# A change to a kernel

A Trainium2 kernel in raw Bass. Each change is traced through the code before it is run; then its result is given, and at the end why.

## The inputs

From the reference program:

~~~python
D_MODEL = 1024
BATCH = 1
SEQ = 256
DEPTH = 2
EPS = 1e-6
A_HEADS = 8
A_DHEAD = 64
A_QK = A_HEADS * 2 * A_DHEAD
A_V = A_HEADS * 2 * A_DHEAD
Q_BLOCK = 128
M_HEADS = 8
M_DQK = 64
M_DV = 128
M_QK = M_HEADS * M_DQK
M_V = M_HEADS * M_DV
CONV_K = 4
CHUNK = 64
F_BIAS_OFFSET = 3.0
D_FF = 2816
FFN_SCALE = 0.5
SPLIT_SIZES = [A_QK, A_QK, A_V, M_QK, M_QK, M_V, M_V, M_HEADS, M_HEADS, 2 * D_MODEL]
SPLIT_IDX = [int(v) for v in np.cumsum(SPLIT_SIZES)[:-1]]
C_IN = int(sum(SPLIT_SIZES))
HEAD_DIM = 64
D_MIX = D_MODEL
GROUP_W = D_MIX // 4
N_HEADS_A = GROUP_W // HEAD_DIM
N_HEADS_B = GROUP_W // HEAD_DIM
N_GROUPS_C = 4
N_GROUPS_D = 4
MOBA_BLOCK = 256
MOBA_TOPK = 3
QBLOCK = 128
ROPE_THETA = 500000.0
ROPE_DIM = HEAD_DIM // 4
SGU_CHUNK = 128
POOL_WINDOWS = (2, 4, 8, 16)
CONV_WIDTH = 3
DN_ALPHA = (2 * DEPTH) ** 0.25
DN_BETA = (8 * DEPTH) ** -0.25
LN_EPS = 1e-5
IN_SPLITS = tuple(int(s) for s in np.cumsum(IN_SIZES)[:-1])
N_IN = int(sum(IN_SIZES))
def setup_inputs(seed=0):
    out = dict(first_inputs(seed))
    for name, value in second_inputs(seed + 1).items():
        if name != "x":
            out[name + "_2"] = value
    return out
def setup_inputs(seed=0):
    import zlib
    import numpy as np
    out = dict(_drawn_inputs(seed))
    spreads = {}
    factors = {'attn_lam_q2': 3.079,
     'conv_b': 2.716,
     'igate_b': 64.0,
     'gate_b': 8.0,
     'b_forget_2': 64.0,
     'sgu_ln_g_2': 8.0,
     'sgu_ln_b_2': 28.806,
     'sgu_b_2': 3.456,
     'pool_scale_2': 2.921,
     'conv_b_2': 6.679}
    for name, (base, spread) in spreads.items():
        noise = np.random.default_rng([zlib.crc32(name.encode()), seed]).standard_normal(out[name].shape)
        drawn = base * np.exp(spread * noise) if base else spread * noise
        out[name] = __import__('jax').numpy.asarray(drawn.astype(out[name].dtype))
    for name, factor in factors.items():
        out[name] = (out[name] * factor).astype(out[name].dtype)
    return out
~~~

## The kernel

This version passes the check below. Parts that the changes do not touch are left out, as marked.

~~~python
import concourse.bass as bass
import math
from concourse import mybir
from contextlib import ExitStack
F32 = mybir.dt.float32
F32R = mybir.dt.float32r
ALU = mybir.AluOpType
ACT = mybir.ActivationFunctionType
AX = mybir.AxisListType
P = 128
T = 256
QT = T // P
# ... lines 13 to 65 left out
def build(nc, x, consts, gains, params, w_up1, w_down1, w_mix1, w_mix2, w_up2, w_down2, out):
    with ExitStack() as ctx:
        place = [(nc.sbuf_base + 63) // 64 * 64]
        def sb(name, shape, dt=F32, at=None):
            size = 4
            for n in shape[1:]:
                size *= n
            here = place[0] if at is None else at
            if at is None:
                place[0] += (size + 63) // 64 * 64
            return nc.alloc_sbuf_tensor_at(name, shape, dt, offset=here), here + (size + 63) // 64 * 64
        def sem(name):
            return ctx.enter_context(nc.semaphore(name))
        w_raw, _ = sb("w_raw", [P, RAW, KT * P])
        w_hi, _ = sb("w_hi", [P, RING, KT * P], F32R)
        w_lo, _ = sb("w_lo", [P, RING, KT * P], F32R)
        xr, _ = sb("x_residual", [P, KT, T])
        y_at = place[0]
        y, _ = sb("y", [P, KT, T])
        y_tok, _ = sb("y_tok", [P, QT, D], at=y_at)
        h32_at = place[0]
        h32, _ = sb("h32", [P, KT, T])
        y_sqr, _ = sb("y_squares", [P, QT, D], at=h32_at)
        mo_tok, _ = sb("out_gate_tok", [P, QT, D], at=h32_at)
        h_hi, _ = sb("h_hi", [P, KT, T], F32R)
        h_lo, _ = sb("h_lo", [P, KT, T], F32R)
        cst, _ = sb("constants", [P, NC])
        gn, _ = sb("gains", [P, NG])
        par, _ = sb("params", [P, NPAR])
        ssq, _ = sb("post_squares", [P, QT])
        ln_post, _ = sb("post_ln", [P, QT])
        rs_post, _ = sb("post_rstd", [P, QT])
        ln_col, _ = sb("pre_ln", [P, QT])
        rs_col, _ = sb("pre_rstd", [P, QT])
        rs_all, _ = sb("mix_rstd", [P, T + QT])
        ln_all, _ = sb("mix_ln", [P, T + QT])
        ident_r, _ = sb("ident_rounded", [P, P], F32R)
        neg_r, _ = sb("neg_keys_rounded", [P, 3 * P], F32R)
        sel_r, _ = sb("row_select", [64, HEADS], F32R)
        eps1, _ = sb("eps1", [P, 1])
        eps2, _ = sb("eps2", [P, 1])
        ln_half, _ = sb("ln_half", [P, 1])
        wn, _ = sb("attn_norm_scaled", [P, 1])
        lamp, _ = sb("lam_products", [P, 2])
        lame, _ = sb("lam_exp", [P, 2])
        nlam, _ = sb("neg_lam", [P, 2])
        spare, _ = sb("credits", [P, 32])
        region = place[0]
        silu_g, _ = sb("silu_g", [P, 2, T])
        cbuf, _ = sb("conv_tiles", [P, 4, T])
        act32, _ = sb("act32", [P, 2, T])
        act_hi, _ = sb("act_hi", [P, NF, T], F32R)
        act_lo, _ = sb("act_lo", [P, NF, T], F32R)
        end_ffn = place[0]
        place[0] = region
        ya_hi, _ = sb("ya_hi", [P, KT, T], F32R)
        ya_lo, _ = sb("ya_lo", [P, KT, T], F32R)
        region2 = place[0]
        aqk, at = sb("attn_qk", [P, 2 * HEADS, T])
        yms_hi, at = sb("ym_hi", [P, KT, T], F32R, at=region2)
        yms_lo, _ = sb("ym_lo", [P, KT, T], F32R, at=at)
        ym_at = place[0]
        av_tok, _ = sb("attn_v_tok", [P, QT, D])
        ym_tok, _ = sb("ym_tok", [P, QT, D], at=ym_at)
        mv_tok, _ = sb("mlstm_v_tok", [P, QT, HEADS, P + 2])
        rows_at = place[0] + 5 * 1024
        gl_at = place[0]
        gl, _ = sb("gates_merge", [P, 16, T])
        o_n, _ = sb("o_normed", [P, QT, 512], at=gl_at)
        num_at = place[0]
        num, at = sb("mlstm_num", [P, QT, 3, P + 2])
        num_sq, at = sb("mlstm_num_squares", [P, QT, 3, P])
        asm, _ = sb("attn_scores", [P, 2, 2, 3 * P], at=num_at)
        aT, _ = sb("attn_T", [P, 3 * P])
# ... lines 140 to 146 stand in the diff
        e_tok, _ = sb("e_cols", [P, QT, HEADS])
        aden, _ = sb("attn_row_sums", [P, HEADS, 4])
        amx, _ = sb("attn_row_max", [P, 4])
        anm, _ = sb("attn_neg_max", [P, 4])
        nsc, _ = sb("neg_scales", [P, 4])
        qsc, _ = sb("q_scales", [P, QT])
        acf, _ = sb("attn_coeffs", [P, 4])
        o_r0, _ = sb("o_row_scales", [P, 4, QT])
        o_var, _ = sb("o_variance", [P, 4, QT])
        o_rs, _ = sb("o_rstd", [P, 4, QT])
        m_den, _ = sb("mlstm_den", [P, QT, 3])
        m_rec, _ = sb("mlstm_rec", [P, QT, 3])
        m_var, _ = sb("mlstm_var", [P, QT, 3])
        m_rs, _ = sb("mlstm_rs", [P, QT, 3])
        row_i, at = sb("row_i", [HEADS, T], at=rows_at)
        row_fm, _ = sb("row_fm", [HEADS, T], at=rows_at)
        row_f, at = sb("row_f", [HEADS, T], at=at)
        row_abs, at = sb("row_abs", [HEADS, T], at=at)
        row_l1, at = sb("row_l1", [HEADS, T], at=at)
        row_min, at = sb("row_min", [HEADS, T], at=at)
        scan_f, at = sb("scan_f", [HEADS, 2, P + T], at=at)
        scan_m, at = sb("scan_m", [HEADS, 2, P + T], at=at)
        neg_m, _ = sb("row_neg_m", [HEADS, T], at=rows_at - 1024)
        assert at == rows_at + 11 * 1024
        end_mix = place[0]
        place[0] = region2
        qk, _ = sb("qk", [P, 8, T])
        v_tok, _ = sb("v_tok", [P, 4, QT, P])
        vT, _ = sb("vT", [P, 2, T])
        sm, _ = sb("scores", [P, 2, 3 * P])
        nmx, _ = sb("neg_max", [P, 4])
        den, _ = sb("row_sums", [P, 4])
        rden, _ = sb("row_scales", [P, 4])
        mx, _ = sb("row_max", [P, 4])
        ya32, _ = sb("ya32", [P, T])
        gv, _ = sb("gelu_v", [P, 2, T])
        gu, _ = sb("gelu_u", [P, 2 * T])
        c32, _ = sb("c32", [P, 2 * T])
        r8, _ = sb("sgu_rstd", [P, 8])
        m8, _ = sb("sgu_mean", [P, 8])
        v8, _ = sb("sgu_var", [P, 8])
        aT8, _ = sb("attn_T8", [P, 8, 3 * P])
        row2_abs, _ = sb("row2_abs", [4, T])
        row2_l1, _ = sb("row2_l1", [4, T])
        row2_min, _ = sb("row2_min", [4, T])
        scan2, _ = sb("scan2", [4, 2, P + T])
        neg_c, _ = sb("row_neg_c", [4, T])
# ... lines 194 to 201 left out
        pda, _ = sb("pool_a", [P, 2, PAD + T], at=pool_at)
        pdb, _ = sb("pool_b", [P, 2, PAD + T], at=pool_at + 2176 + 64)
        d32, _ = sb("d32", [P, 2, T], at=pool_at + 2 * (2176 + 64))
        place[0] = max(end_ffn, end_mix2)
        acc, _ = sb("acc_squares", [P, T])
        rs, _ = sb("rstd", [P, T])
        lnv, _ = sb("ln_variance", [P, T])
# ... lines 209 to 249 left out
        split_done = sem("split_done")
        unit_done = sem("unit_done")
        consts_in = sem("consts_in")
        ones_in = sem("ones_in")
        gains_in = sem("gains_in")
        x_in = [sem(f"x_in{q}") for q in range(4)]
        par_in = sem("par_in")
        par_free = sem("par_free")
        init = sem("init")
        x_ready = sem("x_ready")
        sq_ready = sem("sq_ready")
        stat_ready = sem("stat_ready")
        rstd_ready = sem("rstd_ready")
        hi_act = sem("hi_act")
        h_split = sem("h_split")
        silu_done = sem("silu_done")
        gated = sem("gated")
        act_rounded = sem("act_rounded")
        act_split = sem("act_split")
        acc_ready = sem("acc_ready")
        feed_hi = sem("feed_hi")
        feed_hi_act = sem("feed_hi_act")
        feed_lo = sem("feed_lo")
        pre_squared = sem("pre_squared")
        pre_summed = sem("pre_summed")
        pre_stat = sem("pre_stat")
        pre_ln = sem("pre_ln_ready")
        pre_rs = sem("pre_rs")
        up_out = sem("up_out")
        gate_silu = sem("gate_silu")
        chunk_gated = sem("chunk_gated")
        chunk_turned = sem("chunk_turned")
        chunk_hi = sem("chunk_hi")
        chunk_split = sem("chunk_split")
        acc_first = sem("acc_first")
        post_rs = sem("post_rs")
        y_half = [sem("y_half0"), sem("y_half1")]
        y_turned = sem("y_turned")
        mix_hi = sem("mix_hi")
        mix_lo = sem("mix_lo")
        out_ready = sem("out_ready")
        act_step = sem("act_step")
        dve_step = sem("dve_step")
        chunk_out = sem("chunk_out")
# ... lines 294 to 300 stand in the diff
        gl_sig = sem("gl_sig")
        gate_w_ready = sem("gate_w_ready")
        rows_taken = sem("rows_taken")
        rows_split = sem("rows_split")
        o_squared = sem("o_squared")
        o_stat = sem("o_stat")
        o_rstd = sem("o_rstd")
        o_scaled = sem("o_scaled")
        ya_turned = sem("ya_turned")
        ya_hi_done = sem("ya_hi_done")
        mlstm_sc = sem("mlstm_sc")
        mlstm_qk = sem("mlstm_qk")
        num_ready = sem("num_ready")
        num_taken = sem("num_taken")
        num_squared = sem("num_squared")
        m_stat = sem("m_stat")
        m_rstd = sem("m_rstd")
        ym_turned = sem("ym_turned")
        ym_hi_done = sem("ym_hi_done")
        nm_cleared = sem("nm_cleared")
        e_ready = sem("e_ready")
        mo_ready = sem("mo_ready")
        qk_silu = sem("qk_silu")
        conv_done = sem("conv_done")
        pads_ready = sem("pads_ready")
        gates_raw = sem("gates_raw")
        gate_act = sem("gate_act")
        gate_vec = sem("gate_vec")
        g_turned = sem("g_turned")
        g_tok_ready = sem("g_tok_ready")
        lam_step = sem("lam_step")
        lam_exp = sem("lam_exp")
        sc_ready = sem("sc_ready")
        sc_masked = sem("sc_masked")
        nmax_ready = sem("nmax_ready")
        p_ready = sem("p_ready")
        comb_ready = sem("comb_ready")
        aT_ready = sem("aT_ready")
        aT_stored = sem("aT_stored")
        o_ready = sem("o_ready")
        ya_split = sem("ya_split")
        mw_ready = sem("mw_ready")
        mp_ready = sem("mp_ready")
# ... lines 344 to 395 left out
        U_QK, U_MQK, U_MO, U_MV, U_GL, U_PA, U_PM, U_OUT = 8, 24, 32, 40, 48, 64, 72, 80
        V_CHUNKS, MO_CHUNKS, MV_CHUNKS = (0, 1), (2, 3), (4, 5)
        TOK_FIRST = (0, 4, U_MO, U_MO + 4, U_MV, U_MV + 4)
# ... lines 399 to 403 left out
        def out_bank(i):
            return bank[i % 3 if i < U_MO else (i + 1) % 3][:, 0:T]
# ... lines 406 to 447 left out
        def _(act):
# ... lines 449 to 456 left out
            def hi_next():
# ... lines 458 to 463 left out
                if u >= RING:
                    act.wait_ge(unit_done, u - RING + 1)
                nc.scalar.activation(w_hi[:, u % RING], w_raw[:, u % RAW], ACT.Copy).then_inc(hi_ready, 1)
# ... lines 467 to 477 left out
            def post_norm(n, last, fd):
                def rstd(t):
                    if t == 0:
                        act.wait_ge(acc_first, n + 1)
                    else:
                        act.wait_ge(unit_done, last + 1)
# ... lines 484 to 492 left out
                    nc.scalar.activation(y_tok[:, t, 0:512], acc_tok[t][:, 0:512], ACT.Copy,
# ... lines 494 to 504 left out
            def ffn(l, w):
                f, n = l * 2 + w, l * 3 + 2 * w
                def silu(c):
                    for t in range(QT):
                        if t == 0:
                            act.wait_ge(up_out, f * CHUNKS + c + 1)
                        else:
                            act.wait_ge(unit_done, ffn_at(l, w) + up_at(c, 3) + 1)
# ... lines 513 to 516 left out
                def chunk_round(c):
                    act.wait_ge(chunk_turned, f * CHUNKS + c + 1)
                    if c > 1:
                        act.wait_ge(unit_done, ffn_at(l, w) + down_at(c - 2, 1) + 1)
                    nc.scalar.activation(act_hi[:, 2 * (c % 2):2 * (c % 2) + 2].rearrange("p a t -> p (a t)"),
                                         turned[c % 2][:], ACT.Copy).then_inc(chunk_hi, 1)
# ... lines 523 to 546 left out
            def mixer(l):
                u0, n = mix_at(l), 3 * l + 1
                n8 = l * HEADS
                def store(c, dst):
                    for t in range(QT):
                        if t == 0:
                            act.wait_ge(chunk_out, l * 6 + c + 1)
                        else:
                            act.wait_ge(unit_done, u0 + TOK_FIRST[c] + 4)
# ... lines 556 to 559 left out
                        nc.scalar.activation(out, src, ACT.Copy, scale=rs_all[:, T + t:T + t + 1]).then_inc(tok_stored, 1)
# ... lines 561 to 581 left out
                def attn_turned(h):
# ... lines 583 to 585 left out
                    nc.scalar.activation(aT[:], bank[3][:, 0:3 * P], ACT.Copy).then_inc(aT_stored, 1)
                def o_take(b):
# ... lines 588 to 590 left out
                    for t in range(QT):
                        nc.scalar.activation(o_n[:, t], side[2 + t][:], ACT.Copy).then_inc(o_squared, 1)
# ... lines 593 to 605 left out
                def conv_base(m):
                    act.wait_ge(mqk_scaled, l * 8 + m + 1)
                    nc.scalar.activation(y[:, m], mqs[:, m % 2], ACT.Identity, scale=p1("conv_w", 3 * 8 + m),
# ... lines 609 to 616 left out
                def take_num(g):
# ... lines 618 to 622 left out
                    for t in range(QT):
                        nc.scalar.activation(num[:, t].rearrange("p h d -> p (h d)")[:, 0:w], side[2 + t][:, 0:w],
                                             ACT.Copy).then_inc(num_taken, 1)
# ... lines 626 to 638 left out
                    for j in range(2):
                        nc.scalar.activation(yms_hi[:, 2 * p + j], bank[3][:, j * T:(j + 1) * T], ACT.Identity,
                                             scale=p1("mlstm_norm", 2 * p + j)).then_inc(ym_hi_done, 1)
                for j in range(8):
                    hi_next()
                act.wait_ge(pre_stat, n + 1)
                nc.scalar.activation(ln_all[:], bank[3][:, 0:T + QT], ACT.Ln, bias=eps1[:]).then_inc(pre_ln, 1)
                act.wait_ge(pre_ln, n + 1)
                nc.scalar.activation(rs_all[:], ln_all[:], ACT.Exp, scale=-0.5).then_inc(pre_rs, 1)
                act.wait_ge(pre_rs, n + 1)
                store(0, lambda t: av_tok[:, t, 0:512])
                store(1, lambda t: av_tok[:, t, 512:D])
                for i in range(U_QK, U_OUT):
                    hi_next()
                    if i == U_QK + 2:
                        lam_exponents()
                    if i == U_QK + 3:
                        gates()
                    if i in YA_TURN:
                        k = YA_TURN.index(i)
                        ya_round(k // 2, k % 2)
                    if i % 2 and 11 <= i <= 25:
                        attn_exp((i - 11) // 2)
                    if i % 2 == 0 and 14 <= i <= 28:
                        attn_turned((i - 14) // 2)
                    if i in (21, 29):
                        o_take((i - 21) // 8)
                    if i in (22, 30):
                        o_rstds((i - 22) // 8)
                    if i == 34:
                        nc.scalar.preload_act_table_set("silu_and_others")
                        act.wait_ge(conv_done, (l + 1) * 8)
                        nc.scalar.activation(y[:], y[:], ACT.Silu).then_inc(qk_silu, 1)
                    if i == 41:
                        act.wait_ge(tok_stored, l * 12 + 8)
                        nc.scalar.activation(mo_tok[:], mo_tok[:], ACT.Sigmoid).then_inc(mo_ready, 1)
                        exp_set()
                    if i == 42:
                        act.wait_ge(g_tok_ready, l + 1)
                        nc.scalar.activation(e_tok[:], tok[:, 2 * HEADS:].rearrange("p (a h) -> p a h", a=QT), ACT.Exp,
                                             scale=-1.0).then_inc(e_ready, 1)
                    if i < U_MQK and i % 2 == 0:
                        act.wait_ge(unit_done, u0 + i + 1)
# ... lines 682 to 693 stand in the diff
                    for c in MV_CHUNKS:
                        if i == TOK_FIRST[c] + 3:
                            store(c, lambda t: mv_tok[:, t, (c - 4) * 4:(c - 3) * 4, 0:P])
                    if i >= U_GL and i % 2 == 0 and i < U_GL + 16:
                        mlstm_exp((i - U_GL) // 2)
                    for g, (a, z) in enumerate(GROUPS):
                        if i == U_GL + 1 + 2 * (z - 1):
                            take_num(g)
                        if i == U_GL + 2 + 2 * (z - 1):
                            mlstm_rstd(g)
                    if i in YM_TURN:
                        ym_round(YM_TURN.index(i))
                    if 65 <= i < 69:
                        for m in range(4 * (i - 65), 4 * (i - 64)):
                            act.wait_ge(gl_scaled, l * 16 + m + 1)
                            nc.scalar.activation(gl[:, m], gl[:, m], ACT.Sigmoid,
                                                 bias=p1("gate_b", m)).then_inc(gl_sig, 1)
                    if i == 70:
                        exp_set()
                    if i >= U_PM:
                        m = i - U_PM
                        act.wait_ge(proj_done, l * 24 + 8 + 2 * (m + 1))
                        nc.scalar.activation(h_hi[:, m], gl[:, m], ACT.Copy).then_inc(mix_hi, 1)
                for i in range(U_OUT, U_MIX - 2):
                    hi_next()
                post_norm(n, u0 + U_MIX - 1, n + 1)
            def layer_norm(l, i, g, b):
                e = l * 2 + i
                for m in range(KT):
                    act.wait_ge(centred, e * KT + m + 1)
                    nc.scalar.activation(h32[:, m], y[:, m], ACT.Square).then_inc(sq_ready, 1)
                act.wait_ge(stat_ready, 2 + 2 * e)
                nc.scalar.activation(lnv[:], side[1][:, 0:T], ACT.Ln, bias=eps2[:]).then_inc(act_step, 1)
                act.wait_ge(act_step, stepped())
                nc.scalar.activation(rs[:], lnv[:], ACT.Exp, scale=-0.5).then_inc(rstd_ready, 1)
                for m in range(KT):
                    act.wait_ge(scaled2, e * KT + m + 1)
                    nc.scalar.activation(xr[:, m], y[:, m], ACT.Identity, bias=g2(l, b, m)).then_inc(out_ready, 1)
                    nc.scalar.activation(h_hi[:, m], y[:, m], ACT.Identity, bias=g2(l, b, m)).then_inc(hi_act, 1)
            def conv_ffn(l):
                u0 = conv_at(l)
                nc.scalar.preload_act_table_set("silu_and_others")
                for i in range(NF):
                    act.wait_ge(gated, l * NF + i + 1)
                    for side_i in range(2):
                        s = 2 * (i % 2) + side_i
                        hi_next()
                        act.wait_ge(unit_done, u0 + 2 * i + side_i + 1)
# ... lines 742 to 750 left out
            def mixer2(l):
                u0 = mix2_at(l)
# ... lines 753 to 779 left out
                def pool_scale():
                    act.wait_ge(d_mixed, l + 1)
                    for ct in range(2):
                        r = nc.scalar.activation(d32[:, ct], side[3][:, ct * T:(ct + 1) * T], ACT.Copy,
                                                 scale=p2("pool_scale", ct))
                    r.then_inc(d_ready, 1)
                def value_hi(j):
                    act.wait_ge(o2_ready, l * 4 + j + 1)
                    nc.scalar.activation(ya_hi[:, j], side[3 if j % 2 == 0 else 0][:, 0:T],
                                         ACT.Copy).then_inc(o2_hi, 1)
                def evict(i):
                    b = o_tile[i % 3]
                    act.wait_ge(unit_done, u0 + i + 1)
# ... lines 793 to 796 left out
                    elif i < V_AQ:
                        r = nc.scalar.activation(pda[:, i - V_DP, PAD:], b, ACT.Copy)
                    elif i < V_AV:
                        r = nc.scalar.activation(qk[:, i - V_AQ], b, ACT.Copy)
                    else:
# ... lines 802 to 804 left out
                        r = nc.scalar.activation(vT[:, n % 2], b, ACT.Copy)
# ... lines 806 to 856 left out
        def _(dve):
# ... lines 858 to 952 left out
            def mixer(l):
                u0, n = mix_at(l), 3 * l + 1
# ... lines 955 to 973 left out
                def scales():
                    rs2 = rs_all[:, T:T + QT]
# ... lines 976 to 978 left out
                def rows():
                    dve.wait_ge(gates_raw, l + 1)
                    dve.wait_ge(lam_exp, l + 1)
                    nc.vector.tensor_tensor(row_i[:], bank[3][0:HEADS, 0:T], rs_all[0:HEADS, 0:T], ALU.mult)
                    nc.vector.tensor_tensor(row_f[:], bank[3][32:32 + HEADS, 0:T], rs_all[32:32 + HEADS, 0:T],
# ... lines 984 to 1067 left out
                def conv(m):
                    src = mqs[:, m % 2]
# ... lines 1070 to 1077 left out
                    r.then_inc(conv_done, 1)
# ... lines 1079 to 1124 left out
                        h = 2 * p + j
                        dve.wait_ge(ym_hi_done, n8 + 2 * p + 2)
                        nc.vector.scalar_tensor_tensor(out=yms_lo[:, h], in0=bank[3][:, j * T:(j + 1) * T],
                                                       scalar=p1("mlstm_norm", h), in1=yms_hi[:, h].bitcast(F32),
                                                       op0=ALU.mult, op1=ALU.subtract).then_inc(ym_split, 1)
                def proj(i):
                    m = i - U_PA
                    dve.wait_ge(gl_sig, l * 16 + m + 1)
                    dve.wait_ge(unit_done, u0 + i + 1)
                    nc.vector.tensor_tensor(gl[:, m], gl[:, m], out_bank(i), ALU.mult).then_inc(proj_done, 1)
                    if i >= U_PM:
                        m = i - U_PM
                        dve.wait_ge(proj_done, l * 24 + 8 + 2 * m + 1)
                        nc.vector.tensor_tensor(gl[:, m], gl[:, m], gl[:, 8 + m], ALU.add).then_inc(proj_done, 1)
                        dve.wait_ge(mix_hi, l * KT + m + 1)
                        nc.vector.tensor_tensor(h_lo[:, m], gl[:, m], h_hi[:, m].bitcast(F32),
                                                ALU.subtract).then_inc(mix_lo, 1)
                prepare()
                for j in range(8):
                    lo_next()
                dve.wait_ge(pre_rs, n + 1)
                scales()
                for i in range(U_QK, U_OUT):
                    if i == U_QK + 2:
                        rows()
                    if i % 2 and 11 <= i <= 25:
                        attn_mask((i - 11) // 2)
                    if i % 2 == 0 and 12 <= i <= 26:
                        attn_combine((i - 12) // 2)
                    if i in (22, 30):
                        o_stats((i - 22) // 8)
                    if 16 <= i < 24:
                        gate_max(i - 16)
                    if i == 25:
                        split_rows()
                    if i == 31:
                        g_tok()
                    if i in YA_TURN:
                        k = YA_TURN.index(i)
                        ya_rest(k // 2, k % 2)
                    lo_next()
                    if i in (22, 30):
                        o_scale((i - 22) // 8)
                    if i < U_MQK and i % 2:
# ... lines 1169 to 1174 stand in the diff
                        mlstm_p((i - U_GL) // 2)
                    for g, (a, z) in enumerate(GROUPS):
                        if i == U_GL + 2 + 2 * (z - 1):
                            mlstm_stats(g)
                        if i == U_GL + 3 + 2 * (z - 1):
                            mlstm_out(g)
                    if i in YM_TURN:
                        ym_rest(YM_TURN.index(i))
                    if U_GL <= i < U_PA:
                        dve.wait_ge(unit_done, u0 + i + 1)
                        nc.vector.tensor_tensor(gl[:, i - U_GL], out_bank(i), rs_all[:, 0:T],
                                                ALU.mult).then_inc(gl_scaled, 1)
                    if U_PA <= i:
                        proj(i)
                for i in range(U_OUT, U_MIX - 2):
                    lo_next()
                post_norm(n, n + 1)
            def add_residual(l, i, m, b):
                z = xr[:, m]
                nc.vector.scalar_tensor_tensor(out=z, in0=z, scalar=ALPHA, in1=b, op0=ALU.mult,
                                               op1=ALU.add).then_inc(z_ready, 1)
                dve.wait_ge(z_ready, l * (2 * KT) + (i * KT + 5) + m)
                dve.wait_ge(acc_ready, (l * 2 + i) * (KT + 1) + 1 + m)
                nc.vector.tensor_tensor(acc[:], acc[:], z, ALU.add).then_inc(acc_ready, 1)
            def layer_norm(l, i, g):
                e = l * 2 + i
                dve.wait_ge(stat_ready, 1 + 2 * e)
                for m in range(KT):
                    nc.vector.tensor_tensor(y[:, m], xr[:, m], stat, ALU.subtract).then_inc(centred, 1)
                dve.wait_ge(rstd_ready, 1 + e)
                def rest(m):
                    dve.wait_ge(hi_act, e * KT + m + 1)
                    nc.vector.tensor_tensor(h_lo[:, m], xr[:, m], h_hi[:, m].bitcast(F32),
                                            ALU.subtract).then_inc(h_split, 1)
                for m in range(KT):
                    nc.vector.scalar_tensor_tensor(out=y[:, m], in0=y[:, m], scalar=g2(l, g, m), in1=rs[:],
                                                   op0=ALU.mult, op1=ALU.mult).then_inc(scaled2, 1)
                    if m > 1:
                        rest(m - 2)
                rest(KT - 2)
                rest(KT - 1)
            def conv_ffn(l):
                u0 = conv_at(l)
                for i in range(NF):
# ... lines 1219 to 1240 left out
                for m in range(KT):
                    for part in range(DOWN_PARTS):
                        lo_next()
                    dve.wait_ge(unit_done, u0 + 2 * NF + DOWN_PARTS * (m + 1))
                    add_residual(l, 1, m, o_tile[m % 4])
                layer_norm(l, 1, "ln2_g")
            def mixer2(l):
                u0 = mix2_at(l)
# ... lines 1249 to 1331 left out
                for i in range(U_MIX2 + NONE):
# ... lines 1333 to 1363 left out
                    if i >= V_OUT:
                        dve.wait_ge(unit_done, u0 + i - NONE + 1)
# ... lines 1366 to 1388 left out
                mixer(l)
                nc.vector.memset(spare[:, 10:11], 0.0).then_inc(par_free, 1)
                ffn(l, 1)
            for l in range(DEPTH):
                dve.wait_ge(par_in, l * 16 + 16 * (DEPTH + 1))
                mixer2(l)
                conv_ffn(l)
        @block.gpsimd
        def _(pool):
            credits = ((silu_done, 2), (gated, 2), (act_split, 2))
            for k, (s, n) in enumerate(credits):
                nc.gpsimd.memset(spare[:, k:k + 1], 0.0).then_inc(s, n)
            def split(src, hi, lo, rounded, n, done):
                nc.gpsimd.tensor_tensor(hi, src, ones_t, ALU.mult).then_inc(rounded, 1)
                pool.wait_ge(rounded, n)
                nc.gpsimd.tensor_tensor(lo, src, hi.bitcast(F32), ALU.subtract).then_inc(done, 1)
            ones_t = ones.unsqueeze(1).to_broadcast([P, 2, P])
            def halves(ap):
                return ap.rearrange("p (a b) -> p a b", a=2)
            def pre_sum(f):
                pool.wait_ge(pre_squared, 2 * f + 2)
                for n in (4, 2, 1):
                    nc.gpsimd.tensor_tensor(h32[:, 0:n], h32[:, 0:n], h32[:, n:2 * n], ALU.add).then_inc(pre_summed, 1)
                    if n > 1:
                        pool.wait_ge(pre_summed, 3 * f + (1 if n == 4 else 2))
            def mixer(l):
                u0 = mix_at(l)
                nc.gpsimd.memset(scan_f[:, :, 0:P], 0.0)
                nc.gpsimd.memset(scan_m[:, :, 0:P], 0.0).then_inc(pads_ready, 1)
                nc.gpsimd.memset(nm[:].bitcast(F32), 0.0)
                nc.gpsimd.memset(mv_tok[:, :, :, P:P + 2], 1.0).then_inc(nm_cleared, 1)
                pool.wait_ge(pads_ready, l + 1)
                n = [l * 22, 1]
                def link(ins):
                    n[1] += 1
                    ins.then_inc(gate_vec, 1)
                    pool.wait_ge(gate_vec, n[0] + n[1])
                pool.wait_ge(gate_act, l * 4 + 4)
                pool.wait_ge(gate_vec, l * 22 + 1)
                link(nc.gpsimd.tensor_tensor(scan_f[:, 0, P:], row_min[:], row_l1[:], ALU.subtract))
                k, at = 1, 0
                while k < T:
                    link(nc.gpsimd.tensor_tensor(scan_f[:, 1 - at, P:], scan_f[:, at, P:],
                                                 scan_f[:, at, P - k:P + T - k], ALU.add))
# ... lines 1433 to 1444 stand in the diff
                    pool.wait_ge(gated, n + 3)
                    split(halves(act32[:, i % 2]), halves(act_hi[:, i]), halves(act_lo[:, i]), act_rounded, n + 1,
                          act_split)
            def mixer2(l):
                nc.gpsimd.tensor_tensor(scan2[:, :, 0:P], ones[0:4].unsqueeze(1).to_broadcast([4, 2, P]),
                                        ones[0:4].unsqueeze(1).to_broadcast([4, 2, P]),
                                        ALU.subtract).then_inc(pads_ready, 1)
                nc.gpsimd.memset(pda[:, :, 0:PAD], 0.0)
                nc.gpsimd.memset(pdb[:, :, 0:PAD], 0.0).then_inc(pool_step, 1)
                w = p2("sgu_w", 0, 4 * P).rearrange("p (g t) -> p g t", g=4)
                nc.gpsimd.tensor_tensor(w, w, mask_cols.unsqueeze(1).to_broadcast([P, 4, P]),
                                        ALU.mult).then_inc(sgu_w_masked, 1)
                pool.wait_ge(sgu_xn, l + 1)
                two = xc[:].rearrange("p (a c) -> p a c", a=2)
                out2 = vn[:].rearrange("p (a c) -> p a c", a=2)
                nc.gpsimd.tensor_tensor(two, two, p2("sgu_g", 0, T).unsqueeze(1).to_broadcast([P, 2, T]),
                                        ALU.mult).then_inc(sgu_step, 1)
                pool.wait_ge(sgu_step, l + 1)
                nc.gpsimd.tensor_tensor(out2, two, p2("sgu_b_ln", 0, T).unsqueeze(1).to_broadcast([P, 2, T]),
                                        ALU.add).then_inc(vn_ready, 1)
                n = [l * 10 + 1]
                def link(ins):
                    n[0] = n[0] + 1
                    ins.then_inc(pool_step, 1)
                    pool.wait_ge(pool_step, n[0])
                pool.wait_ge(m2_evict, l * 18 + V_AQ)
                pool.wait_ge(pool_step, l * 10 + 1)
                def doubled(rows, ct, src, dst, back):
                    link(nc.gpsimd.tensor_tensor(dst[rows, ct, PAD:], src[rows, ct, PAD:],
                                                 src[rows, ct, PAD - back:PAD + T - back], ALU.add))
                everything, upper, lower = slice(0, P), slice(64, P), slice(0, 64)
                link(nc.gpsimd.tensor_tensor(pooled[:], pda[:, :, PAD:],
                                             ones[:, 0:1].unsqueeze(1).to_broadcast([P, 2, T]), ALU.mult))
                doubled(everything, 0, pda, pdb, 1)
                doubled(upper, 0, pdb, pda, 2)
                doubled(everything, 1, pda, pdb, 1)
                doubled(everything, 1, pdb, pda, 2)
                doubled(everything, 1, pda, pdb, 4)
                doubled(upper, 1, pdb, pda, 8)
                inv = cst[:, CC["inv_count"]:CC["inv_count"] + 2 * T].rearrange("p (a t) -> p a t", a=2)
                nc.gpsimd.tensor_tensor(pda[upper, :, PAD:], pda[upper, :, PAD:], inv[upper], ALU.mult)
                link(nc.gpsimd.tensor_tensor(pda[lower, :, PAD:], pdb[lower, :, PAD:], inv[lower], ALU.mult))
                link(nc.gpsimd.tensor_tensor(pooled[:], pda[:, :, PAD:], pooled[:], ALU.subtract))
                pool.wait_ge(c_ready, l + 1)
# ... lines 1489 to 1501 left out
            def second_layer(l):
                pool.wait_ge(consts_in, 16)
                pool.wait_ge(unit_done, mix2_at(l))
# ... lines 1505 to 1508 left out
            for l in range(DEPTH):
# ... lines 1510 to 1512 left out
                pool.wait_ge(unit_done, mix_at(l))
# ... lines 1514 to 1521 left out
        def _(pe):
# ... lines 1523 to 1534 left out
            def model_unit(dst, u, hi, lo, waits=None):
# ... lines 1536 to 1539 left out
                r.then_inc(unit_done, 1)
# ... lines 1541 to 1554 left out
            def tail(n, units, operand, waits):
                for t in range(QT):
                    for i, u in enumerate(units):
# ... lines 1558 to 1562 left out
                        if t == 1:
                            r.then_inc(unit_done, 1)
# ... lines 1565 to 1568 left out
            def ffn(l, w):
                f, n, u0 = l * 2 + w, l * 3 + 2 * w, ffn_at(l, w)
                def up(c, j, t):
                    u = u0 + up_at(c, j)
# ... lines 1573 to 1577 left out
                    if t == 1:
                        r.then_inc(unit_done, 1)
                    elif j == 3:
                        r.then_inc(up_out, 1)
                def both(c, j):
                    unit(u0 + up_at(c, j))
# ... lines 1584 to 1602 left out
                def operand(u):
                    d = u - u0 - U_FFN + NF if u - u0 >= U_FFN - 2 else (u - u0 - 8) // 6 * 2 + (u - u0 - 8) % 6
                    c, j = d // 2, d % 2
                    return act_hi[:, 2 * (c % 2) + j], act_lo[:, 2 * (c % 2) + j]
                def down(c, j):
                    u = u0 + down_at(c, j)
# ... lines 1609 to 1616 left out
                    r.then_inc(unit_done, 1)
                for t in range(QT):
                    for j in range(4):
                        if t == 0:
                            unit(u0 + j)
# ... lines 1622 to 1625 left out
                unit(u0 + up_at(1, 1))
# ... lines 1627 to 1644 left out
                tail(n, (u0 + U_FFN - 3, u0 + U_FFN - 2, u0 + U_FFN - 1), operand,
                     lambda u: pe.wait_ge(chunk_split, (f + 1) * CHUNKS))
            def mixer(l):
                n8, n = l * HEADS, 3 * l + 1
                u0 = mix_at(l)
                wg = par[:, C1["w_gates"]:C1["w_gates"] + KT * 64].rearrange("p (k n) -> p k n", k=KT)
                def chunk(c, j, t):
                    u = u0 + TOK_FIRST[c] + j
# ... lines 1653 to 1657 left out
                    if t == 1:
                        r.then_inc(unit_done, 1)
# ... lines 1660 to 1739 left out
                    nc.tensor.matmul(side[1][:, 0:3 * P], ident_r[:], neg_r[:], start=True, stop=False)
                    nc.tensor.matmul(side[1][:, 0:T], row, nm[:], start=False, stop=False)
                    nc.tensor.matmul(side[1][:, T:3 * P], row, nm[:, P:T], start=False,
                                     stop=True).then_inc(mlstm_sc, 1)
                    nc.tensor.matmul(side[0][:, 0:T], k[:, 0:P], q, start=True, stop=True)
                    nc.tensor.matmul(side[0][:, T:3 * P], k[:, P:T], q[:, P:T], start=True,
                                     stop=True).then_inc(mlstm_qk, 1)
                def mlstm_values(h):
                    pe.wait_ge(mp_ready, n8 + h + 1)
                    for g, (a, z) in enumerate(GROUPS):
                        if h == a:
                            if g == 0:
                                pe.wait_ge(tok_stored, l * 12 + 12)
                                pe.wait_ge(nm_cleared, l + 1)
                                pe.wait_ge(o_squared, l * 8 + 6)
                            else:
                                pe.wait_ge(num_taken, (l * 3 + g) * 2)
                            first = a
                        elif a < h < z:
                            first = a
                    at = (h - first) * (P + 2)
                    c, b = slice(at, at + P + 2), h % 2
                    nc.tensor.matmul(side[2][:, c], mp[:, b, 0:P], mv_tok[:, 0, h], start=True, stop=True)
                    nc.tensor.matmul(side[3][:, c], mp[:, b, P:T], mv_tok[:, 0, h], start=True, stop=False)
                    nc.tensor.matmul(side[3][:, c], mp[:, b, T:], mv_tok[:, 1, h], start=False,
                                     stop=True).then_inc(num_ready, 1)
                def ym_turn(p):
                    pe.wait_ge(ym_ready, n8 + 2 * p + 2)
                    if p == 0:
                        pe.wait_ge(ya_split, l * 4 + 4)
                    else:
                        pe.wait_ge(ym_split, n8 + 2 * p)
                    for j in range(2):
                        for t in range(QT):
                            h = 2 * p + j
                            r = nc.tensor.transpose(bank[3][:, blk(2 * j + t)], ym_tok[:, t, h * P:(h + 1) * P], ident)
                    r.then_inc(ym_turned, 1)
                def waits(i):
                    if i < 9:
                        pass
                    elif i < 11:
                        pe.wait_ge(tok_stored, l * 12 + i - 8)
                    elif i < U_MQK + 3:
# ... lines 1783 to 1789 stand in the diff
                        pe.wait_ge(gl_scaled, l * 16 + i - 3 - U_GL + 1)
                    elif i < U_PM + 3:
                        pe.wait_ge(proj_done, l * 24 + i - 3 - U_PA + 1)
                    else:
# ... lines 1794 to 1802 stand in the diff
                    for j in range(4):
                        if t == 0:
                            unit(u0 + j)
                            if j == 3:
                                turn(n - 1, 1)
                        chunk(0, j, t)
                for j in range(4):
                    unit(u0 + 4 + j)
                    for t in range(QT):
                        chunk(1, j, t)
                for i in range(U_QK, U_OUT):
                    if i == U_QK:
                        stat_rows()
                    if i == U_QK + 2:
                        gates()
                    if i % 2 and 11 <= i <= 25:
                        scores((i - 11) // 2)
                    if i % 2 == 0 and 14 <= i <= 28:
                        turn_a((i - 14) // 2)
                    if i % 2 and 15 <= i <= 29:
                        values((i - 15) // 2)
                    if i in YA_TURN:
                        k = YA_TURN.index(i)
                        ya_turn(k // 2, k % 2)
                    if i == 31:
                        g_tok()
                    if U_GL <= i < U_GL + 16 and i % 2 == 0:
                        mlstm_scores((i - U_GL) // 2)
                    if U_GL <= i < U_GL + 16 and i % 2:
                        mlstm_values((i - U_GL) // 2)
                    if i in YM_TURN:
                        ym_turn(YM_TURN.index(i))
                    u = u0 + i
                    unit(u)
                    if U_MO <= i < U_GL:
                        c, j = 2 + (i - U_MO) // 4, (i - U_MO) % 4
                        for t in range(QT):
                            if j == 0:
                                chunk_waits(c, t)
                            chunk(c, j, t)
                        continue
                    waits(i)
                    if i < U_PA:
                        model_unit(out_bank(i), u, h_hi, h_lo)
                    elif i < U_PM:
                        model_unit(out_bank(i), u, ya_hi, ya_lo,
                                   (lambda k: pe.wait_ge(ya_split, l * 4 + 2 * (k // 4) + 2)) if i == U_PA else None)
                    else:
                        model_unit(out_bank(i), u, yms_hi, yms_lo,
                                   (lambda k: pe.wait_ge(ym_split, n8 + k + 1)) if i == U_PM else None)
                def merged(u):
                    k = u - u0 - U_OUT
                    return h_hi[:, k], h_lo[:, k]
                def arrived(u):
                    pe.wait_ge(mix_lo, l * KT + u - u0 - U_OUT + 1)
                for k in range(KT - 3):
                    u = u0 + U_OUT + k
# ... lines 1860 to 1864 left out
                    r.then_inc(unit_done, 1)
                tail(l * 3 + 1, (u0 + U_MIX - 3, u0 + U_MIX - 2, u0 + U_MIX - 1), merged, arrived)
# ... lines 1867 to 1876 left out
            def conv_ffn(l):
                u0, hb = conv_at(l), l * 2 * KT
                for i in range(2 * NF):
                    u, n = u0 + i, l * 2 * NF + i
# ... lines 1881 to 1884 left out
                u = u0 + 2 * NF
                for m in range(KT):
                    pe.wait_ge(z_ready, l * (2 * KT) + KT + m + 1)
                    pe.wait_ge(conv2_done, (l + 1) * 2 * NF + m % 4 + 1)
                    for part in range(DOWN_PARTS):
# ... lines 1890 to 1895 left out
                        r.then_inc(unit_done, 1)
                        u += 1
                layer_norm(l, 1)
            def mixer2(l):
                u0 = mix2_at(l)
# ... lines 1901 to 1992 left out
                for i in range(U_MIX2 + NONE):
# ... lines 1994 to 2014 left out
                    u = u0 + i - (NONE if i >= V_OUT else 0)
                    s = u % RING
                    unit(u)
                    if i < V_NONE:
# ... lines 2019 to 2026 left out
                        r.then_inc(unit_done, 1)
                        if i == 0:
                            forget()
                    else:
# ... lines 2031 to 2039 left out
                        r.then_inc(unit_done, 1)
# ... lines 2041 to 2199 left out
~~~

## The check

Each version is built for the chip and then run in the instruction-level simulator with its race detector on. The run must end, and the outputs must be finite and agree with the reference within bounds. A version can fail by a data race, a semaphore race, a deadlock, NaN or inf, wrong values, a read of memory that it has not written, or a refusal by the build. The simulator fills memory that was never written with NaN and refuses most reads of bytes that still belong to an earlier tile.

## Change 1, to the kernel above

~~~diff
--- before.py
+++ after.py
@@ -140,7 +140,6 @@
         o_sq, _ = sb("o_squares", [P, QT, 512], at=place[0])
         zw, _ = sb("decay", [P, 3 * P])
         mp, _ = sb("mlstm_p", [P, 2, 3 * P])
-        mqr, _ = sb("conv_raw", [P, 2, T])
         mqs, _ = sb("conv_in", [P, 2, T])
         nm, _ = sb("neg_m_rows", [64, T], F32R)
         tok, _ = sb("gate_cols", [P, 4 * HEADS])
@@ -294,7 +293,6 @@
         tok_stored = sem("tok_stored")
         q_stored = sem("q_stored")
         k_stored = sem("k_stored")
-        mqk_taken = sem("mqk_taken")
         mqk_scaled = sem("mqk_scaled")
         mqk_base = sem("mqk_base")
         gl_scaled = sem("gl_scaled")
@@ -682,12 +680,6 @@
                         nc.scalar.activation(aqk[:, (i - U_QK) // 2], out_bank(i), ACT.Copy).then_inc(q_stored, 1)
                     if U_MQK < i <= U_MQK + 8:
                         conv_base(i - 1 - U_MQK)
-                    if U_MQK <= i < U_MO:
-                        m = i - U_MQK
-                        act.wait_ge(unit_done, u0 + i + 1)
-                        if m > 1:
-                            act.wait_ge(mqk_scaled, l * 8 + m - 1)
-                        nc.scalar.activation(mqr[:, m % 2], out_bank(i), ACT.Copy).then_inc(mqk_taken, 1)
                     for c in MO_CHUNKS:
                         if i == TOK_FIRST[c] + 3:
                             store(c, lambda t: mo_tok[:, t, (c - 2) * 512:(c - 1) * 512])
@@ -1169,6 +1161,13 @@
                         dve.wait_ge(unit_done, u0 + i + 1)
                         nc.vector.tensor_tensor(aqk[:, HEADS + (i - U_QK) // 2], out_bank(i), rs_all[:, 0:T],
                                                 ALU.mult).then_inc(k_stored, 1)
+                    if U_MQK <= i < U_MO:
+                        m = i - U_MQK
+                        dve.wait_ge(unit_done, u0 + i + 1)
+                        if m > 1:
+                            dve.wait_ge(conv_done, l * 8 + m - 1)
+                        nc.vector.tensor_tensor(mqs[:, m % 2], out_bank(i), rs_all[:, 0:T],
+                                                ALU.mult).then_inc(mqk_scaled, 1)
                     if U_MQK < i <= U_MQK + 8:
                         conv(i - 1 - U_MQK)
                     if U_GL <= i < U_GL + 16 and i % 2 == 0:
@@ -1433,12 +1432,6 @@
                     k, at = 2 * k, 1 - at
                 link(nc.gpsimd.tensor_tensor(scan_m[:, 0, P:], row_i[:], scan_f[:, at, P:], ALU.subtract))
                 link(nc.gpsimd.tensor_tensor(row_min[:], row_i[:], scan_f[:, at, P:], ALU.subtract))
-                for m in range(8):
-                    pool.wait_ge(mqk_taken, l * 8 + m + 1)
-                    if m > 1:
-                        pool.wait_ge(conv_done, l * 8 + m - 1)
-                    nc.gpsimd.tensor_tensor(mqs[:, m % 2], mqr[:, m % 2], rs_all[:, 0:T],
-                                            ALU.mult).then_inc(mqk_scaled, 1)
             def conv_ffn(l):
                 for i in range(NF):
                     n = l * NF + i
@@ -1783,7 +1776,7 @@
                         h = (i - 3 - U_QK) // 2
                         pe.wait_ge(k_stored if i % 2 == 0 else q_stored, n8 + h + 1)
                     elif i < U_MO:
-                        pe.wait_ge(mqk_taken, l * 8 + i - 3 - U_MQK + 1)
+                        pe.wait_ge(mqk_scaled, l * 8 + i - 3 - U_MQK + 1)
                     elif i < U_GL + 3:
                         pe.wait_ge(tok_stored, l * 12 + 10 + i - U_GL)
                     elif i < U_PA + 3:
@@ -1794,9 +1787,9 @@
                         pe.wait_ge(proj_done, l * 24 + 8 + 2 * (i - 3 - U_PM) + 1)
                 def chunk_waits(c, t):
                     if c == 2:
-                        pe.wait_ge(mqk_taken, l * 8 + 6 + t)
+                        pe.wait_ge(mqk_scaled, l * 8 + 6 + t)
                     elif c == 3 and t == 0:
-                        pe.wait_ge(mqk_taken, l * 8 + 8)
+                        pe.wait_ge(mqk_scaled, l * 8 + 8)
                     elif c > 2:
                         pe.wait_ge(tok_stored, l * 12 + 2 * c - 2 + t)
                 for t in range(QT):
~~~

### Trace

1. The diff, hunk by hunk.
- Hunk 1 drops the SBUF tensor `mqr` [P, 2, T]; `mqs`, `nm`, `tok` and everything placed after them move down.
- Hunk 2 drops the semaphore `mqk_taken`.
- Hunk 3 drops ScalarE's copy of `out_bank(i)` into `mqr` for i = 24..31, with its waits on `unit_done` and `mqk_scaled`.
- Hunk 4 adds a VectorE multiply of `out_bank(i)` by `rs_all[:, 0:T]` into `mqs[:, m % 2]`, waiting on `unit_done` and `conv_done`, incrementing `mqk_scaled`.
- Hunk 5 drops GpSimd's loop of eight multiplies, with its waits on `mqk_taken` and `conv_done`.
- Hunk 6 makes TensorE's `waits(i)` use `mqk_scaled`.
- Hunk 7 does the same in `chunk_waits` for c = 2 and c = 3.

2. Placement. `mqr` took 2 × 256 × 4 = 2048 bytes per partition. Does an alias shift onto something live? `rows_at`, `gl_at` and `num_at` are fixed before `mqr`. `o_sq` is placed `at=place[0]` just before `zw` and spans 2 × 512 × 4 = 4096 bytes. `zw` takes 1536 and `mp` 3072, together 4608, so `o_sq` ends inside `mp` and never reaches `mqs`. `end_mix` only shrinks, and `place[0] = region2` resets the second layer's layout. No new overlap arises.

3. Operand legality. The new `tensor_tensor` has one PSUM input, one SBUF input [128, 256] and an fp32 SBUF output. The Trainium skill, PSUM — Partial Sum Buffer, allows VectorE at most one tensor input from PSUM, and this instruction has exactly one. `rs_all` is written by ScalarE's `Exp` with `then_inc(pre_rs, 1)`, and VectorE runs `dve.wait_ge(pre_rs, n + 1)` before the loop. Every printed use of `mqr` and `mqk_taken` is removed by the diff.

4. Values. Before: `mqr` = bank, then `mqs` = `mqr` × `rs_all`. After: `mqs` = bank × `rs_all`. The copy was fp32 to fp32, so the product is the same.

5. Reading the bank after TensorE writes it. `dve.wait_ge(unit_done, u0 + i + 1)` needs u0+25 at i = 24, u0+29 at i = 28 and u0+32 at i = 31. `model_unit` increments `unit_done` on its matmul `r`. The banks are i % 3: 0, 1, 2, 0, 1, 2, 0, 1 for i = 24..31. Could another engine share the bank at that moment? ScalarE's last read of these banks is the q store at i = 22 (bank 1), and TensorE's `waits(25)` demands `q_stored` ≥ n8+8 before unit 25 is written. The removed ScalarE copy was the only other reader, so VectorE now reads alone.

6. Reusing the bank. `waits(i)` for 27 ≤ i < 32 asks `mqk_scaled` ≥ l·8 + i − 26: 1 at i = 27 (bank 0, last held by unit 24, m = 0), 3 at i = 29, 5 at i = 31 (bank 1, unit 28, m = 4). `mqk_scaled` is now incremented by the very instruction that reads PSUM, on one engine, once per m, eight per layer. `chunk_waits` asks 6 and 7 for c = 2 (units 29 and 30, banks 2 and 0) and 8 for c = 3, t = 0 (unit 31, bank 1). These are the old counts with the same meaning, one per bank read finished. The banks that `chunk` writes are in lines left out. Bank reuse is closed by these waits.

7. Overwriting `mqs[:, m % 2]` against VectorE's `conv(m − 2)`. The multiply for m sits in trip i = 24 + m, and `conv(m − 2)` in trip 23 + m, earlier in the stream. The wait is `conv_done` ≥ l·8 + m − 1: 1 at m = 2, 4 at m = 5, 6 at m = 7. `r.then_inc(conv_done, 1)` ends each `conv`, so `conv(0)` gives 1 and `conv(5)` gives 6. The wait is met by an earlier instruction of the same engine and cannot hang by itself.

8. Overwriting the slot against ScalarE's `conv_base(m − 2)`, which also reads `mqs[:, m % 2]`. Does `conv_done` cover it? GpSimd's removed write had `conv_done` among its guards, and that exact wait moves with the write. The chain needs `conv(m − 2)` to follow `conv_base(m − 2)`; the semaphore `mqk_base` is declared, but its increment and its wait fall in lines left out. For m = 0 and 1 of layer 1, VectorE passes `mlstm_p`, `proj` and whole FFN stages with waits on ScalarE in between, so layer 0's reads are long complete. The guard carried over is unchanged in count.

9. Reading `mqs` after the new write. ScalarE's `conv_base(m)` has `act.wait_ge(mqk_scaled, l * 8 + m + 1)`, which closes its read. VectorE's `conv(m)` reads `src = mqs[:, m % 2]` one trip after its own multiply. The Trainium skill, VectorE: DVE Perf Modes, warns that a same-engine read after write is not made safe by the drain and needs a semaphore. Program order alone therefore does not settle it. The waits at the head of `conv` (lines 1070 to 1077) are left out. The writer was on another engine, so `conv` has a semaphore path from `mqk_scaled`, directly or through `mqk_base`; either path still starts at the instruction that writes `mqs`, because the increment moved with the write.

10. Deadlock. VectorE at trip 26 multiplies m = 2 after `conv(0)` from trip 25. `conv(0)` may need `conv_base(0)` at ScalarE's trip 25, which needs `mqk_scaled` ≥ 1 from VectorE's trip 24. In ScalarE's trip 25, `attn_exp(7)` comes before `conv_base(0)` and depends on VectorE's `attn_mask(7)` at the head of trip 25, ahead of `conv(0)`. TensorE at trip 27 needs m = 0 only, three trips back. At trip 31, VectorE's `g_tok()` needs TensorE's `g_tok()` of trip 31, which follows unit 30, whose wait is m = 3 from VectorE's trip 27. At trip 32, TensorE needs counts 6 and 7 from VectorE's trips 29 and 30; at trip 36 it needs 8 from trip 31. Every new wait except VectorE's `unit_done` points to an earlier trip; that one asks for TensorE's unit of the same trip, whose `mqk_scaled` wait, where it has one, points to an earlier trip; and the dependence on GpSimd's scan finishing first is gone, so no cycle forms.

11. Orderings lost with the removed blocks. ScalarE no longer waits on `unit_done` directly for i = 24..31, but `conv_base(m)` waits on `mqk_scaled`, which follows `unit_done` ≥ u0+25+m, one trip later. Its other printed steps carry their own waits, and `hi_next` has `act.wait_ge(unit_done, u - RING + 1)`. Was the first write of `mqs` protected by GpSimd's order? It now follows unit 24 of the mixer, which is after the preceding FFN whose `act_lo` shares this region; GpSimd's own memsets and scans touch `scan_f`, `scan_m`, `nm`, `mv_tok` and the row tensors, none of which overlap `mqs`. GpSimd's mixer now ends on `link`, which waits on `gate_vec` for its last instruction. VectorE no longer learns of GpSimd's progress through `mqk_scaled`; the scan results have `gate_vec`, and `nm` has `nm_cleared`, whose VectorE waits are in lines left out.

12. Weighing. No printed line shows an unguarded access, a count mismatch or a cycle. The riskiest new access is the VectorE write into `mqs[:, m % 2]` while `conv` and `conv_base` of m − 2 may still read it, closed by `dve.wait_ge(conv_done, l * 8 + m - 1)`. What remains open rests on unprinted waits in `conv` and `split_rows`, where a possible data race would be the first fault. The forecast is that this version passes.

Verdict before the run: it passes the check (chance of passing: 84 in 100).

### Result

The version passed the check. It also gave the right result on a Trainium2 chip.

## Why change 1 passed

A near version failed with a data race:

~~~text
RaceCondition: Single-core race (core 0)
WRITE(conv_in_103) without proper synchronization with prior op READ(conv_in_103) which is DVE instruction #377, but this WRITE is only synchronized with DVE instructions through #376.
[cut]
~~~

From that version to this one:

~~~diff
--- before.py
+++ after.py
@@ -1165,4 +1165,6 @@
                         m = i - U_MQK
                         dve.wait_ge(unit_done, u0 + i + 1)
+                        if m > 1:
+                            dve.wait_ge(conv_done, l * 8 + m - 1)
                         nc.vector.tensor_tensor(mqs[:, m % 2], out_bank(i), rs_all[:, 0:T],
                                                 ALU.mult).then_inc(mqk_scaled, 1)
~~~

The exposed place is the new VectorE write into `mqs[:, m % 2]`. The buffer has two slots, so the multiply for m overwrites what `conv(m - 2)` reads through `src = mqs[:, m % 2]`. With the writer moved from GpSimd to VectorE, reader and writer share one queue. `conv(m - 2)` is issued in trip 23 + m, and the write in trip 24 + m.

The line that holds it is `dve.wait_ge(conv_done, l * 8 + m - 1)`. It asks for 1 at m = 2 and 6 at m = 7 in layer 0, met when `conv(0)` and `conv(5)` reach `r.then_inc(conv_done, 1)`. The passing kernel had the same wait on GpSimd.

The near version lacks only this wait. Its message has a WRITE of `conv_in_103` (`mqs`) synchronized through DVE #376 against a READ at DVE #377. The multiply is the only printed writer of `mqs`, and `conv` is its only printed VectorE reader; the last `conv` on that slot before the multiply for m is `conv(m - 2)`. The message does not give m.

The deciding rule comes from the message: queue order on VectorE does not count as ordering a write after an earlier read. The Trainium skill, VectorE: DVE Perf Modes, measures same-engine read after write as unsafe and does not say about write after read. The near version on a chip: not run.

The trace in hindsight. One remark in step 11 does not hold for `mqs`. If the unprinted `NF` is D_FF / 128 = 22, `act_lo` ends 53248 bytes past `region` and `mqs` starts 78016 bytes past it, so the two do not overlap. The verdict does not depend on this. Step 7 decided it. It paired the multiply for m with `conv(m − 2)`, counted `conv_done` as 1, 4 and 6 at m = 2, 5 and 7, and step 12 named that wait as the closing line. The near version's race is at that place.

Steps 6, 8, 9 and 11 rested on left-out lines: the banks of `chunk`, `mqk_base`, the waits in `conv` and the scan waits. Step 10 guessed the links from `attn_exp(7)` to `attn_mask(7)` and between the two `g_tok()` calls. The pass settles these doubts for the check: no race and no hang appeared.

To carry over. When a producer moves onto the engine that also reads its double-buffered slot, check that the wait on the earlier reader's semaphore moves with it at the same count. The race detector refused this VectorE write after a VectorE read when only queue order stood between them.
